# A change to a kernel

A Trainium2 kernel in Tile. Each change is traced through the code before it is run; then its result is given, and at the end why.

## The inputs

From the reference program:

~~~python
D_MODEL = 1024
BATCH = 1
SEQ = 128
DEPTH = 2
DEC_BATCH = 1
DEC_SEQ = 512
PAST_LEN = 128
GRID_W = 64
EPS = 1e-6
GATE_FLOOR = 1e-30
GDN_HEADS = 4
GDN_DK = 64
GDN_DV = 64
GDN_CONV = 5
GDN_CHUNK = 64
GDN_QK = GDN_HEADS * GDN_DK
GDN_W = GDN_HEADS * GDN_DV
GDN_CONV_CH = 2 * GDN_QK + GDN_W
HG_HEADS = 4
HG_DK = 64
HG_DV = 64
HG_CHUNK = 64
HG_QK = HG_HEADS * HG_DK
HG_W = HG_HEADS * HG_DV
MLA_HEADS = 4
MLA_Q_RANK = 384
MLA_KV_RANK = 256
MLA_NOPE = 128
MLA_ROPE = 64
MLA_DV = 128
MLA_QK = MLA_NOPE + MLA_ROPE
MLA_W = MLA_HEADS * MLA_DV
ROPE_BASE = 10000.0
Q_BLOCK = 128
MIX_W = GDN_W + HG_W + MLA_W
IN_SIZES = (GDN_QK, GDN_QK, GDN_W, GDN_W, 2 * GDN_HEADS, 2 * GDN_HEADS,
            HG_QK, HG_W, 2 * HG_QK, HG_W,
            MLA_Q_RANK, MLA_KV_RANK, MLA_ROPE)
IN_DIM = sum(IN_SIZES)
D_FF = -(-8 * D_MODEL // (3 * 256)) * 256
kernel_name = 'hybrid_gdn_hgrn2_mla_diffusion_step'
F32 = jnp.float32
~~~

The reference program's inputs, by name, type and shape:

~~~text
x_prompt: float32 [1, 128, 1024]
x_sample: float32 [1, 512, 1024]
cache_mla_ckv: float32 [1, 2, 128, 256]
cache_mla_krope: float32 [1, 2, 128, 64]
state_gdn: float32 [1, 2, 2, 4, 64, 64]
state_hgrn: float32 [1, 2, 2, 4, 64, 64]
c: float32 [1, 1024]
c_ctx: float32 [1024]
w_ada: float32 [2, 1024, 6144]
b_ada: float32 [2, 6144]
g_pre_mix: float32 [2, 1024]
g_post_mix: float32 [2, 1024]
g_pre_ffn: float32 [2, 1024]
g_post_ffn: float32 [2, 1024]
w_in: float32 [2, 1024, 3024]
w_out: float32 [2, 1024, 1024]
gdn_conv_w: float32 [2, 768, 5]
gdn_a_log: float32 [2, 2, 4]
gdn_dt_bias: float32 [2, 2, 4]
gdn_norm_w: float32 [2, 64]
hgrn_lb: float32 [2, 256]
hgrn_norm_w: float32 [2, 64]
mla_q_norm_w: float32 [2, 384]
mla_w_uq: float32 [2, 384, 768]
mla_kv_norm_w: float32 [2, 256]
mla_w_ukv: float32 [2, 256, 1024]
w_ffn_in: float32 [2, 1024, 5632]
w_ffn_out: float32 [2, 2816, 1024]
~~~

## The kernel

This version passes the check below. Parts that the changes do not touch are left out, as marked.

~~~python
import math
from contextlib import ExitStack
import numpy as np
import concourse.bass as bass
import concourse.tile as tile
from concourse import mybir
F32 = mybir.dt.float32
F32R = mybir.dt.float32r
U32 = mybir.dt.uint32
AF = mybir.ActivationFunctionType
ALU = mybir.AluOpType
AX = mybir.AxisListType
L = 2
D = 1024
KD = 8
TS, TP, TC = 512, 128, 128
NT = TS + TP
HALF = NT // 2
NC = NT // 64
NCS = TS // 64
NFF = 22
EPS = 1e-6
FLOOR = 1e-30
HALVES = ((0, HALF), (HALF, NT), (HALF, TS), (TS, NT))
SEGS = (((0, HALF, 0),), ((HALF, TS, 0), (TS, NT, 1)), ((HALF, TS, 0),), ((TS, NT, 1),))
BASE = (0, HALF, HALF, HALF)
WHOLE = tuple(enumerate(HALVES[:2]))
def local(piece):
    a, b = HALVES[piece]
    return slice(a - BASE[piece], b - BASE[piece])
QSCALE = 192 ** -0.5
HP = (slice(0, 64), slice(64, 128))
BUFS = {"h": 8, "r": 12, "w0": 7, "w1": 7}
NRAW = 7
NSPLIT = 3
WK = 4
SCRATCH = 4096
EPRI = 40000
WPRI = 20000
ORDER = "g0 g1 i0|2*e0 i1+L0|2*m0+e1 P0|f0 a0|m1+f1"
ALAG, BLAG = 3, 1
NSP, NFILL, NPACE = 6, 8, 8
AD0, AD1 = 7, 3
UTAGS = ("w1", "w1", "w1", "h", "h", "r", "r", "r")
SPRI = 5000
NKEEP = 6
GR = (1, 2), (1, 2)
MPRI = 8000
HPRI = 0
KPRI = 0
CPRI = 8000
T_Q, T_K, T_V, T_Z = 0, 1, 2, 3
W_AB = 8
FIRST = ((W_AB, ("g0", "g1")), (T_V, ("g0", "g1")))
W_HG = 9
W_CQ = 19
W_CKV = 22
N_WIN = 24
V_GPM, V_GOM, V_GPF, V_GOF, V_BADA = 0, 8, 16, 24, 32
V_CONV, V_GNW, V_HNW, V_QNW, V_KNW = 80, 110, 111, 112, 115
V_ALOG, V_DT = 117, 121
NVEC = 125
C_ID, C_OBD, C_L, C_U, C_GM, C_LU = 0, 128, 256, 512, 640, 1024
C_SEL, C_PERM, C_DUP = 1152, 1168, 1296
NCST = 1552
def shape_constants():
# ... lines 67 to 69 left out
    same = (p[:, None] // 64) == (p[None, :] // 64)
# ... lines 71 to 79 left out
    for n, b in enumerate((2, 4, 8, 16, 32)):
        blk = (r // (2 * b)) == (q // (2 * b))
        lo = blk & ((r // b) % 2 == 1) & ((q // b) % 2 == 0)
        up = blk & ((r // b) % 2 == 0) & ((q // b) % 2 == 1)
        c[:, C_GM + (n + 1) * 64:C_GM + (n + 2) * 64] = lo | up
        if b == 16:
            c[:, C_LU:C_LU + 64] = lo
            c[:, C_LU + 64:C_LU + 128] = up
    for hp in range(2):
# ... lines 89 to 99 left out
def rope_tables():
    rows = TS // 64
    row = np.repeat(np.arange(rows, dtype=np.float32), 64)
    col = np.tile(np.arange(64, dtype=np.float32), rows)
# ... lines 104 to 109 left out
    st = sn[:, f // 32, f % 16].T * np.where((f // 16) % 2 == 0, -1.0, 1.0)[:, None]
# ... lines 111 to 114 left out
def gview(arr, g):
    return arr[:, g, 0:NCS] if g < 2 else arr[:, :, NCS:NC]
def pview(t, g):
    if g < 2:
        return t.rearrange("p (c t) -> p c t", t=64)
    return t[:, 0:256].rearrange("p (d c t) -> p d c t", d=2, t=64)
def flat3(ap):
    return ap.rearrange("p c t -> p (c t)")
def all_mask(m):
    return m.unsqueeze(2).to_broadcast([128, 2, NC, 64])
def all_scal(s):
    return s.unsqueeze(3).to_broadcast([128, 2, NC, 64])
def units(g):
    if g < 2:
        return [(g, c, c * 64) for c in range(NCS)]
    return [(d, NCS + c, (d * 2 + c) * 64) for d in range(2) for c in range(NC - NCS)]
def two(ap, i0, i1):
    st = i1 - i0
    if st > 0:
        return ap[:, i0:i1 + 1:st]
    return ap[:, i0:(i1 - 1 if i1 > 0 else None):st]
class Builder:
    def __init__(self, ctx, tc, I, O, dbg=None):
        self.tc, self.nc, self.I, self.O = tc, tc.nc, I, O
        self.dbg = dbg
        mk = lambda n, **k: ctx.enter_context(tc.tile_pool(name=n, bufs=1, **k))
# ... lines 141 to 150 left out
    def nm(self, s):
        self.uid += 1
        return f"{s}_{self.uid}"
    def blk(self, shape, dt=F32, tag=None):
        tag = tag or self.btag
        return self.rp.tile(list(shape), dt, tag=tag, name=self.nm(tag), bufs=BUFS[tag])
    def use(self, ptag, btag):
        self.ptag, self.btag = ptag, btag
    def small(self, tag, shape, bufs=1, dt=F32):
        return self.sp.tile(shape, dt, tag=tag, name=self.nm(tag), bufs=bufs)
    def ps(self, shape=(128, 512), tag=None):
        tag = tag or self.ptag
        if tag == "g":
            self.alt = 1 - getattr(self, "alt", 0)
            tag = f"g{self.alt}"
        return self.pp.tile(list(shape), F32, tag=tag, name=self.nm("m"), bufs=2)
    def tap(self, name, ap):
        if self.dbg is not None:
            self.dbg(self.nc, name, ap)
    def setup(self):
        nc, I = self.nc, self.I
        nc.scalar.preload_act_table_set("natural_log_exp_and_others")
        ct = self.small("ct", [128, KD, 2])
        nc.sync.dma_start(out=ct, in_=I["cT"])
        self.cst = self.cp.tile([128, NCST], F32, name="cst")
        nc.sync.dma_start(out=self.cst[:, 0:C_OBD], in_=I["cst"][:, 0:C_OBD])
        self.vec = self.cp.tile([128, L, NVEC], F32, name="vec")
        nc.sync.dma_start(out=self.vec, in_=I["vecs"])
        c = self.cst
        self.ident = c[:, C_ID:C_ID + 128]
        self.obd = c[:, C_OBD:C_OBD + 128]
        self.Lm = c[:, C_L:C_L + 256].rearrange("p (d j) -> p d j", d=2)
        self.U = c[:, C_U:C_U + 128].rearrange("p (d j) -> p d j", d=2)
        self.GM = c[:, C_GM:C_GM + 384].rearrange("p (b j) -> p b j", b=6)
        self.lo16, self.up16 = c[:, C_LU:C_LU + 64], c[:, C_LU + 64:C_LU + 128]
        self.sel = c[:, C_SEL:C_SEL + 16].rearrange("p (h j) -> p h j", h=2)
        self.perm = c[:, C_PERM:C_PERM + 128]
        self.dup = c[:, C_DUP:C_DUP + 256].rearrange("p (r j) -> p r j", r=2)
        self.onesD = self.cp.tile([128, 128], F32, name="onesD")
        nc.vector.memset(self.onesD, 1.0 / D)
        self.epst = self.cp.tile([128, 1], F32, name="epst")
        nc.vector.memset(self.epst, EPS)
        self.onet = self.cp.tile([128, 1], F32, name="onet")
        nc.vector.memset(self.onet, 1.0)
        self.drP = [self.dp.tile([8, 2 * NC, 16, 16], F32, name=f"drP{i}") for i in range(2)]
        self.drT = [self.dp.tile([8, 2 * NC, 16, 16], F32, name=f"drT{i}") for i in range(2)]
        self.xd = [self.dp.tile([128, KD, NT], F32, name=f"xd{i}") for i in range(3)]
        self.mods, self.mod = {}, {}
        e = self.small("ce", [128, KD, 2])
        self.ex(e, ct, AF.Exp, scale=-1.0)
        nc.vector.tensor_scalar_add(e, e, 1.0)
        nc.vector.reciprocal(e, e)
        self.sc = self.cp.tile([128, KD, 32], F32, name="silu_c")
        nc.vector.memset(self.sc, 0.0)
        nc.vector.tensor_tensor(out=self.sc[:, :, 0:2], in0=ct, in1=e, op=ALU.mult)
        lb = self.small("lbe", [128, L, 2])
        nc.sync.dma_start(out=lb, in_=I["lb"])
        mxl = self.small("lbm", [128, 2])
        nc.vector.tensor_tensor(out=mxl, in0=lb[:, 0], in1=lb[:, 1], op=ALU.max)
        for l in range(L):
            nc.vector.tensor_tensor(out=lb[:, l], in0=lb[:, l], in1=mxl, op=ALU.subtract)
        self.ex(lb, lb, AF.Exp)
        sm = self.small("lbs", [128, 2])
        nc.vector.tensor_tensor(out=sm, in0=lb[:, 0], in1=lb[:, 1], op=ALU.add)
        nc.vector.reciprocal(sm, sm)
        self.lb = self.cp.tile([128, L, 2], F32, name="lbounds")
        self.lb1 = self.cp.tile([128, L, 2], F32, name="lbounds1")
        g = self.small("lbg", [128, L, 2])
        for l in range(L):
            nc.vector.tensor_tensor(out=g[:, l], in0=lb[:, l], in1=sm, op=ALU.mult)
        nc.vector.tensor_tensor(out=g[:, 1], in0=g[:, 0], in1=g[:, 1], op=ALU.add)
        for l in range(L):
            nc.vector.tensor_tensor(out=self.lb[:, l], in0=g[:, l], in1=g[:, 0], op=ALU.subtract)
        nc.vector.tensor_scalar(out=self.lb1, in0=self.lb, scalar1=-1.0, scalar2=1.0, op0=ALU.mult, op1=ALU.add)
    def ada(self, l, groups, tag, btag, depth):
        nc, I = self.nc, self.I
        ring = [self.blk([128, 2, 512], tag=btag) for _ in range(depth)]
        unit = 0
        if l not in self.mods:
            self.mods[l] = self.small("mods", [128, 48, 2], bufs=2)
        mods = self.mods[l]
        for ng in groups:
            acc = self.ps(tag=tag)
            for k in range(KD):
                for j in range(4):
                    raw = ring[unit // 2 % depth][:, unit % 2]
                    unit += 1
                    nc.sync.dma_start(out=raw, in_=I["w_ada"][l, ng, k, j])
                    nc.tensor.matmul(acc[32 * j:32 * j + 32, :], lhsT=self.sc[:, k, :], rhs=raw,
                                     start=(k == 0), stop=(k == KD - 1), tile_position=(0, 32 * j))
                    if j % 2 or k + 1 < KD:
                        yield
            row = ring[unit // 2 % depth][:, unit % 2]
            unit += 1
            nc.scalar.activation(row, acc, AF.Copy)
            tp = self.ps(tag=tag)
            for b in range(4):
                nc.tensor.transpose(tp[:, b * 128:(b + 1) * 128], row[:, b * 128:(b + 1) * 128], self.ident)
            tpv = tp.rearrange("p (b j r) -> p b j r", b=4, j=4)
            for b in range(4):
                mv = mods[:, ng * 16:(ng + 1) * 16].rearrange("p (j b) s -> p j b s", b=4)[:, :, b]
                bv = self.vec[:, l, V_BADA + ng * 16:V_BADA + (ng + 1) * 16].rearrange("p (j b) -> p j b", b=4)[:, :, b]
                nc.vector.tensor_tensor(out=mv, in0=tpv[:, b, :, 0:2],
                                        in1=bv.unsqueeze(2).to_broadcast([128, 4, 2]), op=ALU.add)
            self.ada_end(l, ng)
    def start(self, xs, tag, btag, depth):
        nc, I = self.nc, self.I
# ... lines 258 to 262 left out
        for f in range(2):
# ... lines 264 to 280 left out
            G = self.small("mg", [128, 4, 2], bufs=2)
# ... lines 282 to 286 left out
        cr = self.cp.tile([128, 384], F32R, name="cstr")
# ... lines 288 to 291 left out
    def ada_end(self, l, ng):
        nc = self.nc
        mods = self.mods[l]
        def gv(off):
            return self.vec[:, l, off:off + 8].unsqueeze(2).to_broadcast([128, 8, 2])
        def gain(nme, sc, off):
            t = self.small(nme, [128, 8, 2], bufs=2)
            nc.vector.tensor_scalar_add(t, sc, 1.0)
            nc.vector.tensor_tensor(out=t, in0=t, in1=gv(off), op=ALU.mult)
            return t
        def gate(nme, gt, off):
            t = self.small(nme, [128, 8, 2], bufs=2)
            nc.vector.tensor_tensor(out=t, in0=gt, in1=gv(off), op=ALU.mult)
            return t
# ... lines 306 to 312 left out
        if ng == 2:
            m["G2"] = gain("G2", mods[:, 32:40], V_GPF)
            m["P2"] = gate("P2", mods[:, 40:48], V_GOF)
    def ex(self, dst, src, f, **kw):
        i = self.nc.scalar.activation(dst, src, f, **kw)
        if self.tab is not None:
            self.after(i, self.tab)
        self.exps.append(i)
        return i
    def silu(self, dst, src, wait=True):
        i = self.nc.scalar.activation(dst, src, AF.Silu)
        for e in self.exps if wait else ():
            self.after(i, e)
        self.silus.append(i)
        return i
    def retable(self):
        self.tab = self.nc.scalar.preload_act_table_set("natural_log_exp_and_others")
        for e in self.silus:
            self.after(self.tab, e)
        self.exps, self.silus = [], []
    def after(self, inst, earlier):
        dep = mybir.DependencyInfo(mybir.DependencyClass.NoSync, mybir.DependencyReason.DATA)
        self.tc.add_manual_dep(inst.ins, earlier.ins.name, dep, reason="activation table order")
    def rstd_from(self, dst, src, scale=1.0):
        self.ex(dst, src, AF.Ln, bias=self.epst, scale=scale)
        self.ex(dst, dst, AF.Exp, scale=-0.5)
    def stat(self, btag):
        return self.blk([128, 4, HALF], tag=btag)
    def stat_add(self, st, src, k, sl=slice(0, HALF)):
        nc = self.nc
        t = st[:, 1 + k % 2, sl] if k else st[:, 0, sl]
        nc.scalar.activation(t, src, AF.Square)
        if k:
            nc.vector.tensor_tensor(out=st[:, 0, sl], in0=st[:, 0, sl], in1=t, op=ALU.add)
    def stat_end(self, st, tag, sl=slice(0, HALF)):
        ps = self.ps((128, sl.stop - sl.start), tag)
        self.nc.tensor.matmul(ps, lhsT=self.onesD, rhs=st[:, 0, sl], start=True, stop=True)
        rs = st[:, 3, sl]
        self.rstd_from(rs, ps)
        return rs
    def wide(self, btag, dt=F32):
        ts = [self.blk([128, 4, HALF], dt, btag) for _ in range(2)]
        return lambda k: ts[k // 4][:, k % 4]
    def x_load(self, src, half, btag):
        a, b = HALVES[half]
        ts = [self.blk([128, 4, HALF], tag=btag) for _ in range(2)]
        for g in range(2):
            self.nc.sync.dma_start(out=ts[g], in_=src[:, 4 * g:4 * g + 4, a:b])
        return ts, (lambda k: ts[k // 4][:, k % 4])
    def x_store(self, dst, half, ts):
        a, b = HALVES[half]
        for g in range(2):
            self.nc.sync.dma_start(out=dst[:, 4 * g:4 * g + 4, a:b], in_=ts[g])
    def unit(self, x, half, tag, btag):
        st = self.stat(btag)
        for k in range(KD):
            self.stat_add(st, x(k), k)
        rs = self.stat_end(st, tag)
        for k in range(KD):
            self.nc.vector.tensor_tensor(out=x(k), in0=x(k), in1=rs, op=ALU.mult)
    def modulate(self, x, h, G, sh, half, k0):
        nc = self.nc
        h0 = HALVES[half][0]
        for i in range(4):
            xk, hk, lk = x(k0 + i), h[0](k0 + i), h[1](k0 + i)
            for (a, b, s) in SEGS[half]:
                v, hi = xk[:, a - h0:b - h0], hk[:, a - h0:b - h0]
                nc.scalar.activation(hi, v, AF.Identity, bias=sh[:, i, s:s + 1], scale=G[:, i, s:s + 1])
                nc.vector.tensor_scalar(out=v, in0=v, scalar1=G[:, i, s:s + 1], scalar2=sh[:, i, s:s + 1], op0=ALU.mult, op1=ALU.add)
            nc.vector.tensor_tensor(out=lk, in0=xk, in1=hk.bitcast(F32), op=ALU.subtract)
    def norm_mod(self, x, st, G, sh, half, tag):
        nc = self.nc
        rs = self.stat_end(st, tag)
        hi_, lo_ = self.wide("h", F32R), self.wide("h", F32R)
        h0 = HALVES[half][0]
        for k in range(KD):
            u = self.small("u", [128, HALF], bufs=2)
            for (a, b, s) in SEGS[half]:
                a, b = a - h0, b - h0
                nc.vector.scalar_tensor_tensor(out=u[:, a:b], in0=x(k)[:, a:b], scalar=G[:, k, s:s + 1],
                                               in1=rs[:, a:b], op0=ALU.mult, op1=ALU.mult)
            for (a, b, s) in SEGS[half]:
                a, b = a - h0, b - h0
                hi, lo = hi_(k)[:, a:b], lo_(k)[:, a:b]
                nc.scalar.activation(hi, u[:, a:b], AF.Identity, bias=sh[:, k, s:s + 1])
                nc.vector.scalar_tensor_tensor(out=lo, in0=u[:, a:b], scalar=sh[:, k, s:s + 1],
                                               in1=hi.bitcast(F32), op0=ALU.add, op1=ALU.subtract)
        return hi_, lo_
    def norm_quads(self, ts, st, G, sh, half, tag, own):
        nc = self.nc
        rs = self.stat_end(st, tag)
        h0 = HALVES[half][0]
        parts = []
        for g in range(2):
            for i in range(4):
                k = 4 * g + i
                for (a, b, s) in SEGS[half]:
                    v = ts[g][:, i, a - h0:b - h0]
                    nc.vector.scalar_tensor_tensor(out=v, in0=v, scalar=G[:, k, s:s + 1], in1=rs[:, a - h0:b - h0],
                                                   op0=ALU.mult, op1=ALU.mult)
                    nc.scalar.activation(v, v, AF.Identity, bias=sh[:, k, s:s + 1])
            parts.append(self.quad(ts[g], "h"))
        return parts
    def quad(self, src, btag):
        hi, lo = self.blk([128, 4, HALF], F32R, btag), self.blk([128, 4, HALF], F32R, btag)
        self.split(hi, lo, src)
        return hi, lo
    def combine(self, t0, t1, tags):
        nc = self.nc
        (a11, a12), (a21, a22) = t0, t1
        op = lambda o, a, b, f=ALU.subtract: nc.vector.tensor_tensor(out=o, in0=a, in1=b, op=f)
        op(a22, a21, a22)
        n1 = self.quad(a22, tags[0])
        op(a21, a11, a21)
        op(a11, a22, a11)
        n2 = self.quad(a11, tags[1])
        n3 = self.quad(a21, tags[2])
        op(a12, a12, a11, ALU.add)
        return n1, n2, n3, self.quad(a12, tags[3])
    def seven(self, l, n, A, u, prev, tmp):
        nc = self.nc
        W = self.I["w_ffi"]
        A11, A12, A22, n1, n2, n3, s4 = A
        with self.tc.high_priority(offset=WPRI):
            raw = []
            for j, g in ((0, 0), (1, 0), (1, 1), (0, 1)):
                r = self.wp.tile([128, WK * 128], F32, tag="raw", name=self.nm("raw"), bufs=NRAW)
                nc.sync.dma_start(out=r.rearrange("p (k n) -> p k n", n=128), in_=W[l, 2 * n + j][:, 4 * g:4 * g + 4])
                raw.append(r)
        b0, b1, b2, b3 = raw
        def operand(r):
            wh = self.wp.tile([128, WK, 128], F32R, tag="wh", name=self.nm("wh"), bufs=NSPLIT)
            wl = self.wp.tile([128, WK, 128], F32R, tag="wl", name=self.nm("wl"), bufs=NSPLIT)
            self.split(wh, wl, r.rearrange("p (k n) -> p k n", n=128))
            return wh, wl
        def add(o, a, b):
            nc.vector.tensor_tensor(out=o, in0=a, in1=b, op=ALU.add)
        def product(ps, a, w, first):
            i = 0
            for e, f in ((0, 0), (0, 1), (1, 0)):
                for k in range(4):
                    nc.tensor.matmul(ps, lhsT=w[e][:, k], rhs=a[f][:, k], start=first and i == 0, stop=i == 11,
                                     skip_group_check=not first)
                    i += 1
        ps = lambda t: self.pp.tile([128, HALF], F32, tag=t, name=self.nm("g"), bufs=2)
        first = lambda: self.tc.high_priority(offset=EPRI)
        weight = lambda: self.tc.high_priority(offset=WPRI)
        X, Z, Wp = ps("g0"), ps("g1"), ps("c1")
# ... lines 461 to 463 left out
        with first():
            nc.scalar.activation(tmp[:, 0], X, AF.Copy)
        with weight():
            add(b0, b0, b1)
            t1 = operand(b0)
        product(Z, n1, t1, True)
        with first():
            nc.scalar.activation(tmp[:, 2], Z, AF.Copy)
        if prev is not None:
            prev()
        with weight():
            add(b0, b0, b2)
            t2 = operand(b0)
        product(X, n2, t2, False)
        with first():
            nc.scalar.activation(tmp[:, 1], X, AF.Copy)
        with weight():
            w21 = operand(b3)
        product(Wp, A12, w21, True)
        with first():
            nc.vector.tensor_tensor(out=tmp[:, 0], in0=tmp[:, 0], in1=Wp, op=ALU.add)
        self.silu(tmp[:, 0], tmp[:, 0], False)
        with weight():
            w22 = operand(b2)
            add(b1, b1, b2)
        product(Z, s4, w22, False)
        with first():
            nc.vector.tensor_tensor(out=tmp[:, 1], in0=Z, in1=tmp[:, 1], op=ALU.subtract)
        nc.vector.tensor_tensor(out=u[:, 0:HALF], in0=tmp[:, 0], in1=tmp[:, 1], op=ALU.mult)
        with weight():
            t3 = operand(b1)
            add(b0, b0, b3)
        product(X, n3, t3, False)
        with first():
            nc.vector.tensor_tensor(out=tmp[:, 2], in0=tmp[:, 2], in1=X, op=ALU.subtract)
        def last():
            with weight():
                t4 = operand(b0)
            product(X, A22, t4, False)
            self.silu(tmp[:, 3], X, False)
            nc.vector.tensor_tensor(out=u[:, HALF:NT], in0=tmp[:, 3], in1=tmp[:, 2], op=ALU.mult)
        return last
    def post_norm(self, x, y, st, P, piece, tag, nxt=None):
        nc = self.nc
        sl = local(piece)
        rs = self.stat_end(st, tag, sl)
        for k in range(KD):
            for (a, b, s) in SEGS[piece]:
                v = y(k)[:, a - BASE[piece]:b - BASE[piece]]
                nc.vector.scalar_tensor_tensor(out=v, in0=v, scalar=P[:, k, s:s + 1], in1=st[:, 3, a - BASE[piece]:b - BASE[piece]],
                                               op0=ALU.mult, op1=ALU.mult)
            nc.vector.tensor_tensor(out=x(k)[:, sl], in0=x(k)[:, sl], in1=y(k)[:, sl], op=ALU.add)
            if nxt is not None:
                self.stat_add(nxt, x(k), k)
    def split(self, hi, lo, src):
        self.nc.scalar.activation(hi, src, AF.Copy)
        self.nc.vector.tensor_tensor(out=lo, in0=src, in1=hi.bitcast(F32), op=ALU.subtract)
    def weights(self, dram, nk, keep=None, again=False):
        nc = self.nc
        with self.tc.high_priority(offset=WPRI):
            raw = self.wp.tile([128, WK * 128], F32, tag="raw", name=self.nm("raw"), bufs=NRAW)
            wh = self.wp.tile([128, WK, 128], F32R, tag="wh", name=self.nm("wh"), bufs=NSPLIT)
            wl = keep if keep is not None else self.wp.tile([128, WK, 128], F32R, tag="wl", name=self.nm("wl"), bufs=NSPLIT)
            r3 = raw.rearrange("p (k n) -> p k n", n=128)
            nc.sync.dma_start(out=r3[:, :nk], in_=dram)
            if again:
                nc.scalar.activation(wh[:, :nk], r3[:, :nk], AF.Copy)
            else:
                self.split(wh[:, :nk], wl[:, :nk], r3[:, :nk])
        return wh, wl
    def gemm_acc(self, ps, dram, rhs, nk, k0, keep=None, again=False):
        n = min(WK, nk - k0)
        wh, wl = self.weights(dram[:, k0:k0 + n], n, None if keep is None else keep[:, k0:k0 + n], again)
        for k in range(n):
            kk = k0 + k
            for i, (w, e) in enumerate(((wh, 0), (wh, 1), (wl, 0))):
                for h in ps:
                    self.nc.tensor.matmul(ps[h], lhsT=w[:, k], rhs=rhs(e, kk, h),
                                          start=(kk == 0 and i == 0), stop=(kk == nk - 1 and i == 2))
    def gemm_ps(self, halves, tags=("g0", "g1")):
        return {h: self.pp.tile([128, HALVES[h][1] - HALVES[h][0]], F32, tag=tags[h % 2], name=self.nm("g"), bufs=2) for h in halves}
    def gemm(self, dram, rhs, nk, halves=(0, 1), keep=None, again=False):
        ps = self.gemm_ps(halves)
        for k0 in range(0, nk, WK):
            self.gemm_acc(ps, dram, rhs, nk, k0, keep, again)
        return ps
    def out(self, ps, dst):
        for h, p in ps.items():
            a, b = HALVES[h]
            self.nc.scalar.activation(dst[:, a:b], p, AF.Copy)
    def log_sigmoid(self, dst, src, t):
        nc = self.nc
        nc.scalar.activation(t, src, AF.Abs)
        self.ex(t, t, AF.Exp, scale=-1.0)
        self.ex(t, t, AF.Ln, bias=self.onet)
        nc.vector.scalar_tensor_tensor(out=dst, in0=src, scalar=0.0, in1=t, op0=ALU.min, op1=ALU.subtract)
    def gates(self, l, ps):
        nc = self.nc
        mkab = self.mkab
        for h, (a, b) in WHOLE:
            nc.scalar.activation(mkab[0:80, a:b], ps[h][0:80], AF.Copy)
        ab = self.ps((128, NC, 8))
        for c in range(NC):
# ... lines 567 to 570 left out
        def bc(ap):
            return ap.unsqueeze(2).to_broadcast([128, 4, NC])
        xa = self.small("ga_x", [128, 2, 4, NC])
        nc.vector.tensor_tensor(out=xa[:, 0], in0=abv[:, 0], in1=bc(self.vec[:, l, V_DT:V_DT + 4]), op=ALU.add)
        nc.vector.tensor_scalar_mul(xa[:, 1], abv[:, 1], -1.0)
        t = self.small("ga_t", [128, 2, 4, NC])
        nc.scalar.activation(t, xa, AF.Abs)
        self.ex(t, t, AF.Exp, scale=-1.0)
        self.ex(t, t, AF.Ln, bias=self.onet)
        nc.vector.scalar_tensor_tensor(out=t, in0=xa, scalar=0.0, in1=t, op0=ALU.max, op1=ALU.add)
        beta = self.small("beta", [128, 4, NC])
        self.ex(beta, t[:, 1], AF.Exp, scale=-1.0)
        na = self.small("ga_n", [128, 4])
        self.ex(na, self.vec[:, l, V_ALOG:V_ALOG + 4], AF.Exp)
# ... lines 585 to 608 left out
    def conv(self, l, ps, j, cb, acc):
        nc = self.nc
        for a in (0, TS + 2, NT + 4):
            nc.gpsimd.memset(cb[:, a:a + 2], 0.0)
        nc.scalar.activation(cb[:, 2:2 + HALF], ps[0], AF.Copy)
        nc.scalar.activation(cb[:, 2 + HALF:2 + TS], ps[1][:, 0:TS - HALF], AF.Copy)
        nc.scalar.activation(cb[:, 4 + TS:4 + NT], ps[1][:, TS - HALF:HALF], AF.Copy)
        w = lambda i: self.vec[:, l, V_CONV + j * 5 + i:V_CONV + j * 5 + i + 1]
        nc.vector.tensor_scalar_mul(acc, cb[:, 0:NT + 2], w(0))
        for i in range(1, 5):
            nc.vector.scalar_tensor_tensor(out=acc, in0=cb[:, i:i + NT + 2], scalar=w(i), in1=acc, op0=ALU.mult, op1=ALU.add)
# ... lines 620 to 679 left out
    def gdn_main(self, l, pr, KQ, VT):
# ... lines 681 to 684 left out
        E = self.blk([128, 2, NC, 64])
        EG = self.blk([128, 2, NC, 64])
# ... lines 687 to 706 left out
        P = self.blk([128, 2, NC, 64])
# ... lines 708 to 728 left out
        LN, W = lanes[:80, 0], lanes[:80, 1]
        lanes2 = self.blk([128, 2, 2, 16, 16])
        A = lanes2[:80, 0]
# ... lines 732 to 734 left out
        X = self.blk([128, 2, NC, 64])
# ... lines 736 to 753 left out
        K_, V = KQ[:, 1], VT[:, 0].rearrange("p (c t) -> p c t", t=64)
        self.token_major([lambda i: KQ[:, 0, 2 * i:2 * i + 2].rearrange("p c t -> p (c t)"), lambda i: VT[:, 0, i * 128:i * 128 + 128]], [K_, V])
        QD = EG
        PZ = self.blk([128, 2, NC, 64])
# ... lines 758 to 761 left out
        Y = self.blk([128, 2, NC, 64])
        nc.vector.transpose(flat(Y), flat(X))
        TR = self.blk([128, 2, NC, 64])
# ... lines 765 to 782 left out
        R = self.blk([128, 2, NC, 64])
# ... lines 784 to 804 left out
        SH = self.blk([128, 2, NC, 64])
        VN = self.blk([128, 2, NC, 64])
# ... lines 807 to 809 left out
        bt = btail.rearrange("p d c -> p (d c)")
# ... lines 811 to 866 left out
        w0 = W_HG + pr * 5
# ... lines 868 to 873 left out
        ps = inp(w0 + 4, halves)
        for half in halves:
# ... lines 876 to 879 left out
    def hgrn_main(self, l, pr, qv, f):
        nc = self.nc
        Q, VT = qv[:, 0], qv[:, 1]
        lb, lb1 = self.lb[:, l, pr:pr + 1], self.lb1[:, l, pr:pr + 1]
        grp = ((0, NCS), (NCS, NC))
        QP = self.blk([128, 2, NT])
        KS = self.blk([128, 2, NT])
        nc.scalar.activation(QP, f, AF.Abs)
        self.ex(QP, QP, AF.Exp, scale=-1.0)
        self.ex(QP, QP, AF.Ln, bias=self.onet)
        nc.vector.scalar_tensor_tensor(out=KS, in0=f, scalar=0.0, in1=QP, op0=ALU.max, op1=ALU.add)
        nc.vector.scalar_tensor_tensor(out=f, in0=f, scalar=0.0, in1=QP, op0=ALU.min, op1=ALU.subtract)
        self.ex(KS, KS, AF.Exp, scale=-1.0)
        self.ex(f, f, AF.Exp)
        nc.scalar.activation(KS, KS, AF.Copy, scale=lb1)
        nc.scalar.activation(f, f, AF.Identity, scale=lb1, bias=lb)
        nc.vector.tensor_scalar_max(f, f, FLOOR)
        AV = self.blk([128, 2, NC, 64])
        att, VK = AV[:, 0], AV[:, 1]
        KT = self.blk([128, 2, NC, 64])
        self.token_major([lambda i: VT[:, i * 128:i * 128 + 128]], [VK])
        def halves_of(t, c, h, b):
            v = t[h, 0, c * 64:c * 64 + 64]
            return bass.AP(v.tensor, v.offset, [[v.ap[0][0], 64], [2 * b, 32 // b], [NT + b, 2], [1, b]])
# ... lines 904 to 932 left out
        for bi in range(6):
            b = 1 << bi
            KM = pair[:, 1 - bi % 2]
# ... lines 936 to 940 left out
            T = prod[b]
# ... lines 942 to 951 left out
        SH = self.blk([128, 2, NC, 64])
# ... lines 953 to 989 left out
    def rms_tiles(self, l, raw, off, ss):
        nc = self.nc
        n = len(raw)
        for a, b in HALVES[:2]:
            ps = self.ps((128, HALF), "g")
            nc.tensor.matmul(ps, lhsT=self.onesD, rhs=ss[:, a:b], start=True, stop=True)
            rs = ss[:, a:b]
            self.rstd_from(rs, ps, scale=float(D) / (n * 128))
            for k in range(n):
                nc.vector.scalar_tensor_tensor(out=raw[k][:, a:b], in0=raw[k][:, a:b], scalar=self.vec[:, l, off + k:off + k + 1],
                                               in1=rs, op0=ALU.mult, op1=ALU.mult)
    def mla_raw(self, l, ml, inp, sums):
        nc = self.nc
        for raw, w0, off, ss in ((ml[0], W_CKV, V_KNW, sums[:, 0]), (ml[1], W_CQ, V_QNW, sums[:, 1])):
# ... lines 1004 to 1017 left out
    def mla_proj(self, l, ckv, cq):
        nc = self.nc
        I = self.I
# ... lines 1021 to 1054 left out
        V = [self.blk([128, 2, 512], tag="r") for j in range(3)]
# ... lines 1056 to 1069 left out
        for h in range(4):
            wh, wl = self.weights(I["w_uk"][l, h], 2)
            ps = [self.pp.tile([128, n], F32, tag=f"g{j}", name=self.nm("g"), bufs=2) for j, n in enumerate((TS, TC + TP))]
# ... lines 1073 to 1084 left out
        for kt in range(6):
            ps = self.pp.tile([128, 512], F32, tag=f"g{kt % 2}", name=self.nm("g"), bufs=2)
# ... lines 1087 to 1106 left out
        lo = self.blk([128, 2, NT], F32R, "r")
# ... lines 1108 to 1121 left out
    def attention(self, l, state, mix, heads):
# ... lines 1123 to 1126 left out
        def scores(i, h, qt):
# ... lines 1128 to 1130 left out
            P = ring["P"][:, i % 2]
# ... lines 1132 to 1160 left out
        def spread(i, h, qt, P):
            if i % 2 == 0:
                ring["T"] = self.blk([128, 2, NT], tag="h")
            PT = ring["T"][:, i % 2]
# ... lines 1165 to 1202 left out
    def silu_mul(self, fs, pa, pb):
        nc = self.nc
        for h in pa:
            a, b = HALVES[h]
            u = self.small("su", [128, HALF], bufs=2)
            self.silu(u, pa[h], False)
            nc.vector.tensor_tensor(out=u, in0=u, in1=pb[h], op=ALU.mult)
            self.split(fs[:, 0, a:b], fs[:, 1, a:b], u)
    def chain(self, job, steps):
        pace, names = job.split("*") if "*" in job else ("1", job)
        def run():
            for x in names.split("+"):
                g = steps[x[0]](int(x[1]))
                if g is not None:
                    yield from g
        return int(pace), run()
    def together(self, jobs):
        runs = [[n, g, (self.ptag, self.btag)] for n, g in jobs]
        while runs:
            for r in list(runs):
                self.use(*r[2])
                for _ in range(r[0]):
                    if next(r[1], runs) is runs:
                        runs.remove(r)
                        break
                r[2] = (self.ptag, self.btag)
    def layer(self, l, h):
        nc, I = self.nc, self.I
# ... lines 1231 to 1233 left out
        if l == 0:
            for n, tags in FIRST:
                pre[n] = self.gemm_ps((0, 1), tags)
            for k0 in range(0, KD, WK):
                for n in pre:
                    self.gemm_acc(pre[n], I["w_in"][l, n], hv, KD, k0)
        inp = lambda n, halves=(0, 1): pre.pop(n) if n in pre else self.gemm(I["w_in"][l, n], hv, KD, halves)
        filler = self.ada(l, GR[l], "c1", "w1", AD0)
        fill = lambda n: [next(filler, None) for _ in range(n)]
        rb = lambda shape: self.blk(shape, tag="r")
# ... lines 1244 to 1246 left out
        if l > 0:
            hg[0] = rb([128, 2, NT])
            hs[0] = (rb([128, 2, NT]), rb([128, 2, NT]), hg[0][:, 0])
            for _ in self.hgrn_raw(l, 0, inp, hs[0], (0,)):
                pass
        self.use("c0", "w0")
        self.gates(l, inp(W_AB))
        terms, gd, mix, st, mb = [None] * 4, [None] * 2, [None] * 8, [None, None], []
        def gdn(pr):
            self.use(f"c{pr}", f"w{pr}")
            gd[pr] = (rb([128, 2, NC, 64]), rb([128, 2, NT]))
            self.gdn_raw(l, pr, inp, *gd[pr])
            if pr == 0:
                fill(100)
            terms[pr] = self.gdn_main(l, pr, *gd[pr])
        def gdn_end(pr):
            self.use(f"c{pr}", f"w{pr}")
            KQ, VT = gd[pr]
            yield from self.mix_out(VT[:, 0], terms[pr])
            mix[pr] = self.finish_mixer(VT[:, 0], VT[:, 1], self.vec[:, l, V_GNW:V_GNW + 1], f"w{pr}")
        def mla_in():
            r = mb or [rb([128, 2, NT]) for _ in range(2)]
            st[0] = [r[0][:, 0], r[0][:, 1]], [r[1][:, 0], r[1][:, 1], r2[:, 0]]
            yield from self.mla_raw(l, st[0], inp, rb([128, 2, NT]))
        def mla():
            self.use("g", "h")
            st[1] = yield from self.mla_proj(l, *st[0])
        def hgrn_in(pr):
            if hs[pr] is None:
                if hg[0] is None:
                    hg[0] = rb([128, 2, NT])
                hs[pr] = (rb([128, 2, NT]), rb([128, 2, NT]), hg[0][:, pr])
                if not mb:
                    mb.extend(rb([128, 2, NT]) for _ in range(2))
                yield from self.hgrn_raw(l, pr, inp, hs[pr], (0, 1))
            else:
                yield from self.hgrn_raw(l, pr, inp, hs[pr], (1,))
        def hgrn(pr):
            self.use(f"c{pr}", f"w{pr}")
            terms[2 + pr] = yield from self.hgrn_main(l, pr, hs[pr][0], hs[pr][1])
        def hgrn_end(pr):
            self.use(f"c{pr}", f"w{pr}")
            yield from self.mix_out(hs[pr][0][:, 0], terms[2 + pr])
            mix[2 + pr] = self.finish_mixer(hs[pr][0][:, 0], hs[pr][2], self.vec[:, l, V_HNW:V_HNW + 1], f"w{pr}")
        steps = {"g": gdn, "e": gdn_end, "i": hgrn_in, "m": hgrn, "f": hgrn_end, "L": lambda n: mla_in(), "P": lambda n: mla(),
                 "a": lambda n: self.attention(l, st[1], mix, range(4))}
        for group in ORDER.split():
            self.together([self.chain(job, steps) for job in group.split("|")])
        mr = lambda e, k, s: mix[k][:, e, HALVES[s][0]:HALVES[s][1]]
        h2, xs = [None, None], [None, None]
        keep = [self.blk([128, KD, 128], F32R, "h") for _ in range(NKEEP)]
        xin = I["xT"] if l == 0 else self.xd[2 * l - 1]
        for s in range(2):
            tag, bt = f"c{s}", ("w1", "r")[s]
            y = self.wide(bt)
            sy = self.stat(bt)
            for n in range(KD):
                ps = self.gemm(I["w_out"][l, n], mr, KD, (s,), keep[n] if n < NKEEP else None, s > 0 and n < NKEEP)
                nc.scalar.activation(y(n), ps[s], AF.Copy)
                self.stat_add(sy, y(n), n)
            ts, x = self.x_load(xin, s, bt)
            sx = self.stat(bt)
            self.post_norm(x, y, sy, m["P1"], s, tag, sx)
            self.x_store(self.xd[2 * l], s, ts)
            xs[s] = ts
            h2[s] = self.norm_quads(ts, sx, m["G2"], m["sh2"], s, tag, bt)
        fs = [self.blk([128, 2, NT], F32R, "w0") for n in range(NSP)]
        ffi = lambda n, halves: self.gemm(I["w_ffi"][l, n], lambda e, k, s: h2[s][k // 4][e][:, k % 4], KD, halves)
        filler = self.ada(l + 1, tuple(g for g in range(3) if g not in GR[l + 1]), "c0", "r", AD1) if l + 1 < L else iter(())
        for halves in ((0,), (1,)):
            for n in range(NSP):
                pa = ffi(2 * n, halves)
                pb = ffi(2 * n + 1, halves)
                with self.tc.high_priority(offset=SPRI if 0 in halves else 0):
                    self.silu_mul(fs[n], pa, pb)
                if n == 0 and 1 in halves:
                    combos = self.combine(xs[0], xs[1], ("w1", "r", "w1", "r"))
        A = (h2[0][0], h2[0][1], h2[1][1]) + combos
        last, us = None, []
        for i, n in enumerate(range(NSP, NFF)):
            if i % 2 == 0:
                pair = self.blk([128, 2, NT], tag=UTAGS[i // 2])
            us.append(pair[:, i % 2])
            last = self.seven(l, n, A, us[-1], last, rb([128, 4, HALF]))
            if n >= NFILL:
                fill(NPACE)
        last()
        fill(100)
        self.retable()
        for u, tag in zip(us, ["w0"] * (7 - NSP) + ["r"] * 4 + ["w1"] * 7 + ["r"] * 4):
            fs.append(self.blk([128, 2, NT], F32R, tag))
            self.split(fs[-1][:, 0], fs[-1][:, 1], u)
        ys = [self.wide("r") for s in range(2)]
        sy = [self.stat(("h", "w0")[s]) for s in range(2)]
        ffo = lambda n, halves: self.gemm(I["w_ffo"][l, n], lambda e, k, s: fs[k][:, e, HALVES[s][0]:HALVES[s][1]], NFF, halves)
        nl = self.mod.get(l + 1)
        hn, xs = [None, None], {}
        for pieces, ns in (((0, 1), range(4)),) + tuple(((q,), range(4, KD)) for q in (0, 1)):
            for n in ns:
                ps = ffo(n, pieces)
                for q in pieces:
                    s, sl = min(q, 1), local(q)
                    nc.scalar.activation(ys[s](n)[:, sl], ps[q], AF.Copy)
                    self.stat_add(sy[s], ys[s](n)[:, sl], n, sl)
            if len(pieces) == 2:
                continue
            q = pieces[0]
            s = min(q, 1)
            tag, bt = f"c{s}", ("h", "w0")[s]
            if s not in xs:
                xs[s] = self.x_load(self.xd[2 * l], s, bt)
            ts, x = xs[s]
            if nl is None:
                self.post_norm(x, ys[s], sy[s], m["P2"], q, tag)
                a, b = HALVES[q]
                for g in range(2):
                    nc.sync.dma_start(out=self.O["yT"][:, 4 * g:4 * g + 4, a:b], in_=ts[g][:, :, local(q)])
            else:
                sx = self.stat(bt)
                self.post_norm(x, ys[s], sy[s], m["P2"], q, tag, sx)
                self.x_store(self.xd[2 * l + 1], s, ts)
                hn[s] = self.norm_mod(x, sx, nl["G1"], nl["sh1"], s, tag)
        return hn
    def run(self):
        self.setup()
        xs = [self.x_load(self.I["xT"], s, "r")[1] for s in range(2)]
        for s in range(2):
            self.unit(xs[s], s, f"c{s}", "w1")
        h = self.start(xs, "c0", "w0", 7)
        for l in range(L):
            h = self.layer(l, h)
def body(tc, I, O, dbg=None):
    with ExitStack() as ctx:
        Builder(ctx, tc, I, O, dbg).run()
def layout(inp):
    f = {k: np.asarray(v) for k, v in inp.items()}
    a = {}
    x = np.concatenate([f["x_sample"][0], f["x_prompt"][0]], axis=0)
    a["xT"] = x.T.reshape(KD, 128, NT).transpose(1, 0, 2)
    cc = np.stack([f["c"][0], f["c_ctx"]], axis=1)
    a["cT"] = cc.reshape(KD, 128, 2).transpose(1, 0, 2)
    a["w_ada"] = f["w_ada"].reshape(L, KD, 128, 3, 4, 512).transpose(0, 3, 1, 4, 2, 5)
    def vec(n, cols):
        return f[n].reshape(L, cols, 128).transpose(2, 0, 1)
    def dup(v):
        return np.concatenate([v, v], axis=1).T[:, :, None]
    cw = f["gdn_conv_w"].reshape(L, 6, 128, 5).transpose(2, 0, 1, 3).reshape(128, L, 30)
    def perhead(v):
        o = v.reshape(L, 2, 2, 2).transpose(3, 0, 2, 1).reshape(2, L, 4)
        return np.repeat(o, 64, axis=0)
# ... lines 1397 to 1404 left out
    o = 0
    for n, s in (("gq", 256), ("gk", 256), ("gv", 256), ("gz", 256), ("ga", 8), ("gb", 8), ("hq", 256), ("hi", 256),
                 ("hf", 512), ("hg", 256), ("cq", 384), ("ckv", 256), ("kr", 64)):
        off[n] = (o, s)
        o += s
    def take(n, i0, n_):
        return w[:, :, off[n][0] + i0:off[n][0] + i0 + n_]
# ... lines 1412 to 1416 left out
    for pr in range(2):
        cols += [take("hq", pr * 128, 128), take("hf", pr * 128, 128), take("hf", 256 + pr * 128, 128),
                 take("hi", pr * 128, 128), take("hg", pr * 128, 128)]
    cols += [take("cq", k * 128, 128) for k in range(3)] + [take("ckv", k * 128, 128) for k in range(2)]
    def tiles(m):
        l, k, n = m.shape
        return m.reshape(l, k // 128, 128, n // 128, 128).transpose(0, 3, 2, 1, 4)
# ... lines 1424 to 1436 left out
    def st(v):
        return v[0].reshape(L, 2, 2, 2, 64, 64).transpose(0, 3, 4, 1, 2, 5).reshape(L, 128, 2, 2, 64)
# ... lines 1439 to 1443 left out
_OUTS = {"yT": (128, KD, NT), "ckv": (L, 128, 2, TP), "kr": (L, 64, TP), "gst": (L, 128, 2, 2, 64), "hst": (L, 128, 2, 2, 64)}
def results(r):
    y = np.asarray(r["yT"]).transpose(2, 1, 0).reshape(NT, D)
    ckv = np.asarray(r["ckv"]).transpose(0, 3, 2, 1).reshape(1, L, TP, 256)
    kr = np.asarray(r["kr"]).transpose(0, 2, 1)[None]
    def st(v):
        return np.ascontiguousarray(np.asarray(v).reshape(L, 2, 64, 2, 2, 64).transpose(0, 3, 4, 1, 2, 5).reshape(1, L, 2, 4, 64, 64))
    return (np.ascontiguousarray(y[None, TS:]), np.ascontiguousarray(y[None, :TS]), np.ascontiguousarray(ckv),
            np.ascontiguousarray(kr), st(r["gst"]), st(r["hst"]))
def kernel(**inputs):
# ... lines 1454 to 1456 left out
    arrays, I, O = {}, {}, {}
    for name, a in layout(inputs).items():
        arrays[f"in_{name}_dram"] = a
        I[name] = nc.dram_tensor(f"in_{name}_dram", a.shape, mybir.dt.from_np(a.dtype), kind="ExternalInput").ap()
    for name, shape in _OUTS.items():
        O[name] = nc.dram_tensor(f"out_{name}_dram", shape, F32, kind="ExternalOutput").ap()
# ... lines 1463 to 1467 left out
~~~

## The check

Each version is built for the chip and then run in the instruction-level simulator with its race detector on. The run must end, and the outputs must be finite and agree with the reference within bounds. A version can fail by a data race, a semaphore race, a deadlock, NaN or inf, wrong values, a read of memory that it has not written, or a refusal by the build. The simulator fills memory that was never written with NaN and refuses most reads of bytes that still belong to an earlier tile. Tile gives a tile its slot at its first write; tiles of one tag take their slots in the order in which the code first writes them, while other ready work may be reordered; a deadlock over slots is found when the kernel is built.

## Change 1, to the kernel above

~~~diff
--- before.py
+++ after.py
@@ -39,9 +39,9 @@
 WPRI = 20000
 ORDER = "g0 g1 i0|2*e0 i1+L0|2*m0+e1 P0|f0 a0|m1+f1"
 ALAG, BLAG = 3, 1
-NSP, NFILL, NPACE = 6, 8, 8
+NSP, NFILL, NPACE = 5, 7, 8
 AD0, AD1 = 7, 3
-UTAGS = ("w1", "w1", "w1", "h", "h", "r", "r", "r")
+UTAGS = ("w0", "w1", "w1", "w1", "h", "h", "r", "r", "r")
 SPRI = 5000
 NKEEP = 6
 GR = (1, 2), (1, 2)
@@ -380,37 +380,20 @@
                 nc.scalar.activation(hi, v, AF.Identity, bias=sh[:, i, s:s + 1], scale=G[:, i, s:s + 1])
                 nc.vector.tensor_scalar(out=v, in0=v, scalar1=G[:, i, s:s + 1], scalar2=sh[:, i, s:s + 1], op0=ALU.mult, op1=ALU.add)
             nc.vector.tensor_tensor(out=lk, in0=xk, in1=hk.bitcast(F32), op=ALU.subtract)
-    def norm_mod(self, x, st, G, sh, half, tag):
-        nc = self.nc
-        rs = self.stat_end(st, tag)
-        hi_, lo_ = self.wide("h", F32R), self.wide("h", F32R)
-        h0 = HALVES[half][0]
-        for k in range(KD):
-            u = self.small("u", [128, HALF], bufs=2)
-            for (a, b, s) in SEGS[half]:
-                a, b = a - h0, b - h0
-                nc.vector.scalar_tensor_tensor(out=u[:, a:b], in0=x(k)[:, a:b], scalar=G[:, k, s:s + 1],
-                                               in1=rs[:, a:b], op0=ALU.mult, op1=ALU.mult)
-            for (a, b, s) in SEGS[half]:
-                a, b = a - h0, b - h0
-                hi, lo = hi_(k)[:, a:b], lo_(k)[:, a:b]
-                nc.scalar.activation(hi, u[:, a:b], AF.Identity, bias=sh[:, k, s:s + 1])
-                nc.vector.scalar_tensor_tensor(out=lo, in0=u[:, a:b], scalar=sh[:, k, s:s + 1],
-                                               in1=hi.bitcast(F32), op0=ALU.add, op1=ALU.subtract)
-        return hi_, lo_
-    def norm_quads(self, ts, st, G, sh, half, tag, own):
+    def norm_quads(self, xs, ts, st, G, sh, half, tag):
         nc = self.nc
         rs = self.stat_end(st, tag)
         h0 = HALVES[half][0]
         parts = []
         for g in range(2):
+            for i in (0, 2):
+                nc.vector.tensor_tensor(out=ts[g][:, i:i + 2], in0=xs[g][:, i:i + 2],
+                                        in1=rs.unsqueeze(1).to_broadcast([128, 2, HALF]), op=ALU.mult)
             for i in range(4):
                 k = 4 * g + i
                 for (a, b, s) in SEGS[half]:
                     v = ts[g][:, i, a - h0:b - h0]
-                    nc.vector.scalar_tensor_tensor(out=v, in0=v, scalar=G[:, k, s:s + 1], in1=rs[:, a - h0:b - h0],
-                                                   op0=ALU.mult, op1=ALU.mult)
-                    nc.scalar.activation(v, v, AF.Identity, bias=sh[:, k, s:s + 1])
+                    nc.scalar.activation(v, v, AF.Identity, bias=sh[:, k, s:s + 1], scale=G[:, k, s:s + 1])
             parts.append(self.quad(ts[g], "h"))
         return parts
     def quad(self, src, btag):
@@ -503,18 +486,23 @@
             self.silu(tmp[:, 3], X, False)
             nc.vector.tensor_tensor(out=u[:, HALF:NT], in0=tmp[:, 3], in1=tmp[:, 2], op=ALU.mult)
         return last
-    def post_norm(self, x, y, st, P, piece, tag, nxt=None):
-        nc = self.nc
-        sl = local(piece)
-        rs = self.stat_end(st, tag, sl)
-        for k in range(KD):
-            for (a, b, s) in SEGS[piece]:
-                v = y(k)[:, a - BASE[piece]:b - BASE[piece]]
-                nc.vector.scalar_tensor_tensor(out=v, in0=v, scalar=P[:, k, s:s + 1], in1=st[:, 3, a - BASE[piece]:b - BASE[piece]],
-                                               op0=ALU.mult, op1=ALU.mult)
-            nc.vector.tensor_tensor(out=x(k)[:, sl], in0=x(k)[:, sl], in1=y(k)[:, sl], op=ALU.add)
+    def scaled(self, y, st, ps, P, n, half):
+        for (a, b, s) in SEGS[half]:
+            a, b = a - BASE[half], b - BASE[half]
+            self.nc.scalar.activation(y[:, a:b], ps[:, a:b], AF.Copy, scale=P[:, n, s:s + 1])
+        self.stat_add(st, ps, n)
+    def post_norm(self, xs, ys, st, tag, nxt=None, out=None):
+        nc = self.nc
+        rs = self.stat_end(st, tag)
+        for k in range(0, KD, 2):
+            x, y = (t[k // 4][:, k % 4:k % 4 + 2] for t in (xs, ys))
+            nc.vector.tensor_tensor(out=y, in0=y, in1=rs.unsqueeze(1).to_broadcast([128, 2, HALF]), op=ALU.mult)
+            nc.vector.tensor_tensor(out=x, in0=x, in1=y, op=ALU.add)
             if nxt is not None:
-                self.stat_add(nxt, x(k), k)
+                for i in range(2):
+                    self.stat_add(nxt, x[:, i], k + i)
+            if out is not None:
+                nc.sync.dma_start(out=out[:, k:k + 2], in_=x)
     def split(self, hi, lo, src):
         self.nc.scalar.activation(hi, src, AF.Copy)
         self.nc.vector.tensor_tensor(out=lo, in0=src, in1=hi.bitcast(F32), op=ALU.subtract)
@@ -1298,18 +1286,17 @@
         xin = I["xT"] if l == 0 else self.xd[2 * l - 1]
         for s in range(2):
             tag, bt = f"c{s}", ("w1", "r")[s]
-            y = self.wide(bt)
+            y = [self.blk([128, 4, HALF], tag=bt) for _ in range(2)]
             sy = self.stat(bt)
             for n in range(KD):
                 ps = self.gemm(I["w_out"][l, n], mr, KD, (s,), keep[n] if n < NKEEP else None, s > 0 and n < NKEEP)
-                nc.scalar.activation(y(n), ps[s], AF.Copy)
-                self.stat_add(sy, y(n), n)
+                self.scaled(y[n // 4][:, n % 4], sy, ps[s], m["P1"], n, s)
             ts, x = self.x_load(xin, s, bt)
             sx = self.stat(bt)
-            self.post_norm(x, y, sy, m["P1"], s, tag, sx)
+            self.post_norm(ts, y, sy, tag, sx)
             self.x_store(self.xd[2 * l], s, ts)
-            xs[s] = ts
-            h2[s] = self.norm_quads(ts, sx, m["G2"], m["sh2"], s, tag, bt)
+            xs[s] = y
+            h2[s] = self.norm_quads(ts, y, sx, m["G2"], m["sh2"], s, tag)
         fs = [self.blk([128, 2, NT], F32R, "w0") for n in range(NSP)]
         ffi = lambda n, halves: self.gemm(I["w_ffi"][l, n], lambda e, k, s: h2[s][k // 4][e][:, k % 4], KD, halves)
         filler = self.ada(l + 1, tuple(g for g in range(3) if g not in GR[l + 1]), "c0", "r", AD1) if l + 1 < L else iter(())
@@ -1333,39 +1320,33 @@
         last()
         fill(100)
         self.retable()
-        for u, tag in zip(us, ["w0"] * (7 - NSP) + ["r"] * 4 + ["w1"] * 7 + ["r"] * 4):
+        for u, tag in zip(us, ["w0"] + ["r"] * 4 + ["w1"] * 7 + ["r"] * 4 + ["w0"] * (6 - NSP)):
             fs.append(self.blk([128, 2, NT], F32R, tag))
             self.split(fs[-1][:, 0], fs[-1][:, 1], u)
-        ys = [self.wide("r") for s in range(2)]
-        sy = [self.stat(("h", "w0")[s]) for s in range(2)]
+        ys = [[self.blk([128, 4, HALF], tag="r") for _ in range(2)] for s in range(2)]
+        sy = [self.stat("h") for s in range(2)]
         ffo = lambda n, halves: self.gemm(I["w_ffo"][l, n], lambda e, k, s: fs[k][:, e, HALVES[s][0]:HALVES[s][1]], NFF, halves)
         nl = self.mod.get(l + 1)
-        hn, xs = [None, None], {}
+        hn = [None, None]
         for pieces, ns in (((0, 1), range(4)),) + tuple(((q,), range(4, KD)) for q in (0, 1)):
             for n in ns:
                 ps = ffo(n, pieces)
-                for q in pieces:
-                    s, sl = min(q, 1), local(q)
-                    nc.scalar.activation(ys[s](n)[:, sl], ps[q], AF.Copy)
-                    self.stat_add(sy[s], ys[s](n)[:, sl], n, sl)
+                for s in pieces:
+                    self.scaled(ys[s][n // 4][:, n % 4], sy[s], ps[s], m["P2"], n, s)
             if len(pieces) == 2:
                 continue
-            q = pieces[0]
-            s = min(q, 1)
+            s = pieces[0]
             tag, bt = f"c{s}", ("h", "w0")[s]
-            if s not in xs:
-                xs[s] = self.x_load(self.xd[2 * l], s, bt)
-            ts, x = xs[s]
+            ts, x = self.x_load(self.xd[2 * l], s, bt)
             if nl is None:
-                self.post_norm(x, ys[s], sy[s], m["P2"], q, tag)
-                a, b = HALVES[q]
-                for g in range(2):
-                    nc.sync.dma_start(out=self.O["yT"][:, 4 * g:4 * g + 4, a:b], in_=ts[g][:, :, local(q)])
+                a, b = HALVES[s]
+                self.post_norm(ts, ys[s], sy[s], tag, out=self.O["yT"][:, :, a:b])
             else:
                 sx = self.stat(bt)
-                self.post_norm(x, ys[s], sy[s], m["P2"], q, tag, sx)
+                self.post_norm(ts, ys[s], sy[s], tag, sx)
                 self.x_store(self.xd[2 * l + 1], s, ts)
-                hn[s] = self.norm_mod(x, sx, nl["G1"], nl["sh1"], s, tag)
+                p = self.norm_quads(ts, ys[s], sx, nl["G1"], nl["sh1"], s, tag)
+                hn[s] = [lambda k, e=e, p=p: p[k // 4][e][:, k % 4] for e in range(2)]
         return hn
     def run(self):
         self.setup()
~~~

### Trace

1. The diff in order.
 - `NSP` 6→5 and `NFILL` 8→7: five products take the direct path into tag w0 and 17 go through `seven`.
 - `UTAGS` grows to 9 entries, a w0 first.
 - `norm_mod` is deleted, with its use of the small tag "u".
 - `norm_quads` takes a source `xs` and a destination `ts`. Gain and shift go into one ScalarE op.
 - `post_norm` works on pairs of k, and the gate P moves into the new `scaled`, which reads PSUM.
 - In the `w_out` loop y becomes a list, and `xs[s] = y`.
 - The tag list for the late `fs` changes, and both `sy` go to h.
 - The tail loop uses `norm_quads`, and `hn` becomes a list of lambdas.

2. Lengths. `range(NSP, NFF)` is 5..21, 17 trips. i=0 takes `UTAGS[0]`="w0", i=8 takes `UTAGS[4]`="h", and i=16 takes `UTAGS[8]`="r", the last of nine. The late list is 1+4+7+4+(6-5)=17, so `zip` drops nothing and `fs` ends at 5+17=22=NFF.

3. Do the weight indices still match? `seven` reads `W[l, 2 * n + j]` from n=5, and `ffi` reads 2n and 2n+1 for n=0..4. Unit 5 moves to the other path and none is missed. Pair 8 has only its first half written, and `us` refers only to that half.

4. Slots of w0 (7). `fs` 0..4 make 5, pair 0 makes 6, and us[0]'s split makes 7. us[16] asks for w0 last. Pair 0 is free once us[1] is split, and us[1] goes to r. So 6+1=7. No cycle, provided r has room.

5. Slots of r (12) in the sevens. Combos take 4 (tags[1] and tags[3], two tiles each), tmp of n and n-1 take 2, the ada ring 3, u pairs 3: 12. The ring needs 30 yields, four trips of 8 from n=7, so it is finished before pair 6 at i=12 (n=17). Even if it lingered, 12 fits.

6. r after the sevens. Three pairs plus us[1..4] is 7. us[12], us[13] make 9, and pair 6 goes (8). us[14], us[15] make 10, and pair 7 goes (9). us[16] frees pair 8, leaving 8. `ys` adds 4: exactly 12. All 8 fs tiles and 4 ys coexist. If tmp or combos are still held at us[1], that is 9+4=13 asked, but the sevens owe nothing to those splits, so they release first.

7. Slots of w1 (7). Combos take 4, and u pairs 1..3 take 3: 7, the two y tiles of s=0 being free after `combine`. While combine runs, 2+4=6. Late splits us[5..11]: pairs 2 and 3 remain (pair 1 left with us[3]). us[5] makes 3, pair 2 goes; us[6], us[7] make 4, pair 3 goes; us[8..11] make 7. Closed.

8. Slots of h (8) in the sevens. `h2` holds 8 tiles, and `h2[1][0]` is not in A, so its two tiles free after the direct products. Pairs 4 and 5 take those two, giving 8.

9. Is h enough in the tail, where both `sy` and four quad tiles per half now live? First writes run: sy0, sy1, ts0 ×2, sx0, parts0 ×4, parts1 ×4. At parts0, sy0 has had its last read in `post_norm`, leaving sy1+2+1=4, plus 4 =8. At parts1, ts0 and sx0 are gone and sy1's last read (`rs` in `post_norm` of s=1) precedes `norm_quads` of s=1: 4+4=8. sy1's release needs only the s=1 gemms and `x_load`, none of which waits on parts0. Tight, but acyclic.

10. Why could `sy[1]` not stay in w0? `scaled` runs `self.stat_add(st, ps, n)` from PSUM. With w0 full of fs until the last ffo gemm, a stat in w0 would hold a PSUM bank that those gemms need. The change has `self.stat("h")` for both, and h is free after the sevens and the splits of us[8..11]. That closes the cycle question.

11. Tail loads for s=1. `x_load(..., "w0")` asks 2 and `sx` 1, while fs fill w0. They are emitted after the s=1 gemms, the last readers of fs, and nothing before them waits on those loads.

12. The `w_out` loop. In code order, live in tag bt: y 2, sy 1, ts 2, sx 1, six tiles when `sx` is first written. That equals the old peak, since there too sx was written at k=0. Afterwards y is kept instead of ts: 2 tiles either way. What `finish_mixer` holds in w0 and w1 is left out and is not altered. `keep` 6 in h plus the first quad is 8; the second quad waits for s=1's gemms, which read `keep` and `mix`, not h2. No loop.

13. Values of `scaled`/`post_norm`. y = P·ps and the statistic is over unscaled `ps`, then y·rs is added to x. The old form took the square of the unscaled y and multiplied by P and rs. Same product. Segments for half 1: a-BASE gives 0:192 with s=0 and 192:320 with s=1. Full width is covered.

14. Is P1 or P2 ready that early? `fill(100)` in `gdn(0)` exhausts the groups (1, 2) generator (60 yields), and `ada_end` writes `m["P2"]` at ng==2. The P1 line is in the left-out part, but the old code read it in the same loop body.

15. Legality. `AF.Copy` with a pointer scale already occurs as `scale=lb1`. Identity with both pointers occurs in `modulate`. ScalarE may read PSUM. VectorE `tensor_tensor` over [128,2,320] with a stride-0 middle dim has both inputs in SBUF, starting at partition 0.

16. `norm_quads`. y is overwritten by x·rs, after `post_norm`'s add read y; a same-tile dependency orders it. Identity gives G·(x·rs)+sh, and `quad` splits it. `combine` gets `xs[s] = y`, the modulated values, exactly what ts held before. Pairs i in (0, 2) cover 0..3. `x_store` reads ts, which nothing now overwrites.

17. Does `hn` bind correctly? `lambda k, e=e, p=p: p[k // 4][e][:, k % 4]` fixes e and p per lambda. p is [(hi,lo),(hi,lo)] by k quad. The consumer `hv` is left out; the former value was a pair of one-argument callables, and this is the same form.

18. Final output. `out[:, k:k + 2]` of `yT[:, :, a:b]` is [128,2,320], matching x; k=0,2,4,6 for both halves covers 8×640. Each DMA follows the add to its own pair. `norm_mod` and `local` have no other printed user that breaks.

19. Precision: one more hidden block of 128 goes through the seven-product form, 17 instead of 16. The error barely moves.

20. Weighing. No fault was found. The riskiest new accesses are the PSUM reads by `stat_add` into `sy[1]` and the h count of exactly 8; `self.stat("h")` and the release of sy0 before parts0 close them. The forecast is a pass, with slot deadlock as the residual risk because several counts are exact.

Verdict before the run: it passes the check (chance of passing: 86 in 100).

### Result

The version passed the check. It also gave the right result on a Trainium2 chip.

## Why change 1 passed

A near version deadlocked:

~~~text
DeadlockException: Deadlock detected!
Tile w1_1814_11892 (needed by I-11900, InstDMACopy from kernel.py::238) is waiting for a slot of tag 'w1' of pool 'region' (bufs=7); all of that tag's slots are held by w1_1444_9531, w1_1445_9534, w1_1446_9537, w1_1447_9540, w1_1448_9543, w1_1449_9546, w1_1450_9549.
Tile w0_1455_9564 (needed by I-9565, InstActivation from kernel.py::507) is waiting for a slot of tag 'w0' of pool 'region' (bufs=7); all of that tag's slots are held by w0_1414_9358, w0_1439_9516, w0_886_6263, w0_887_6264, w0_888_6265, w0_889_6266, w0_890_6267.
[cut]
~~~

From that version to this one:

~~~diff
--- before.py
+++ after.py
@@ -42,5 +42,5 @@
 NSP, NFILL, NPACE = 5, 7, 8
 AD0, AD1 = 7, 3
-UTAGS = ("w1", "w1", "w1", "h", "h", "r", "r", "r", "w0")
+UTAGS = ("w0", "w1", "w1", "w1", "h", "h", "r", "r", "r")
 SPRI = 5000
 NKEEP = 6
~~~

The place is tag w0, with 7 slots. `fs` 0..4 hold 5 until the `ffo` products. The late list starts with `["w0"]` and ends with `["w0"] * (6 - NSP)`, so us[0] and us[16] take the other two.

A u pair in w0 must therefore be gone before us[16] is split. With `UTAGS` starting with "w0", that pair holds us[0] and us[1]. us[0]'s split takes the seventh slot, us[1]'s goes to r, and the pair is then free for us[16].

The near version put "w0" last, so pair 8, which holds only us[16], lived in w0. Its message fits: w0_1455, needed by an activation, waits on w0_886 to w0_890 (likely `fs` 0..4), w0_1439 (likely us[0]'s split) and w0_1414 (likely pair 8). Pair 8 can go only after us[16]'s split, and that split waits for pair 8's slot.

The names count out: 1439 plus 16 is 1455, and 1444 to 1450 are us[5..11] in w1. Those wait for `ffo`, which needs every `fs`, so the next DMA into w1 is likely a consequence.

The deciding rule comes from the code and the message: the source of a split must not hold the slot its result needs.

The trace in hindsight. Step 4 decided it: 5+1+1=7, with pair 0 free once us[1] is split into r, so us[16] gets a slot. That is exactly the count the near version fails. Step 10 rightly explains why `sy[1]` left w0; that variant is not run.



Steps 12, 14 and 17 leaned on left-out lines (`finish_mixer`, the P1 line, `hv`); the pass settles them for the build and the simulator. It also shows that the slots counted in steps 6, 7 and 9 suffice (12 in r, 7 in w1, 8 in h), though it does not show that each peak is reached. The last step named the h count among the riskiest points and did not name w0, which was just as full. The result on a Trainium2 chip was reported separately and was right.

To carry over. When a change moves tiles between tags and copies them later into a full tag, list for each late copy which tile it reads and which slot it needs. A source held in the full tag must be released by copies that do not need its own slot.
